# Transformer layer mixing stick-breaking attention, mLSTM and pooling, then gated FFN

A Trainium2 kernel in Tile, and a series of changes to it. Each change is traced through the code, then its result is given.

The kernel normalises 16 meta tokens and 256 input tokens, projects them in eleven column groups, and sends each projected block through `evac` to stick-breaking heads, mLSTM heads or pooling. Head work is written as Python generators, which `refill` moves from `queue` to `active` and `tick` advances between the matmuls of later groups; their temporaries share the `wa` slots of `wk` and the four `mx` PSUM banks. Large products split each fp32 operand into a high and a low part and accumulate three matmuls in PSUM. The mixed heads, held in `mixhi` and `mixlo`, then pass through the output projection, a residual add, a second norm and the gated FFN. Tile derives waits from the reads and writes in code order, and a tile takes over a slot only when the earlier tile there has been released.

## The inputs

The reference program's inputs, by name, type and shape:

~~~text
x: float32 [1, 256, 2048]
meta_tokens: float32 [16, 2048]
w_in: float32 [1, 2048, 5132]
ml_conv_w: float32 [1, 4, 768]
ml_igate_b: float32 [1, 6]
ml_fgate_b: float32 [1, 6]
pool_w: float32 [1, 4, 128, 128]
pool_scale: float32 [1, 4, 128]
w_out: float32 [1, 2048, 2048]
g_mix_pre: float32 [1, 2048]
g_mix_post: float32 [1, 2048]
g_ffn_pre: float32 [1, 2048]
g_ffn_post: float32 [1, 2048]
w_gate_up: float32 [1, 2048, 11264]
w_down: float32 [1, 5632, 2048]
~~~

## The kernel

This version passes the check below.

~~~python
import math
from collections import deque
from contextlib import ExitStack
import concourse.bass as bass
import concourse.tile as tile
from concourse import mybir
from concourse.masks import make_identity
from concourse._compat import with_exitstack
F32 = mybir.dt.float32
F32R = mybir.dt.float32r
AF = mybir.ActivationFunctionType
ALU = mybir.AluOpType
AX = mybir.AxisListType
PSUM = bass.MemoryType.PSUM
P = 128
D = 2048
KT = D // P
NMETA = 16
NT = 256
T = NMETA + NT
HID = 5632
NF = HID // P
EPS = 1e-6
NH = 6
WINDOWS = (2, 4, 8, 16)
OQ, OK, OV, OO, OG, OSQ, OSK, OSV, OP = 0, 384, 768, 1536, 2304, 2316, 3084, 3852, 4620
MB = 1024
NEG = -1.0e30
BIG = 3.0e38
@with_exitstack
def tile_hybrid_layer(
    ctx: ExitStack,
    tc: tile.TileContext,
    x: bass.AP,
    meta: bass.AP,
    w_in: bass.AP,
    conv_w: bass.AP,
    ig_b: bass.AP,
    fg_b: bass.AP,
    pool_w: bass.AP,
    pool_scale: bass.AP,
    w_out: bass.AP,
    g_mix_pre: bass.AP,
    g_mix_post: bass.AP,
    g_ffn_pre: bass.AP,
    g_ffn_post: bass.AP,
    w_gu: bass.AP,
    w_down: bass.AP,
    out: bass.AP,
):
    nc = tc.nc
    vec, act, pe, pool, sp = nc.vector, nc.scalar, nc.tensor, nc.gpsimd, nc.sync
    cst = ctx.enter_context(tc.tile_pool(name="cst", bufs=1))
    wp = ctx.enter_context(tc.tile_pool(name="wp", bufs=1))
    big = ctx.enter_context(tc.tile_pool(name="big", bufs=1))
    psa = ctx.enter_context(tc.tile_pool(name="psa", bufs=1, space=PSUM))
    psm = ctx.enter_context(tc.tile_pool(name="psm", bufs=4, space=PSUM))
    uid = [0]
    def nm(s):
        uid[0] += 1
        return f"{s}_{uid[0]}"
    def acc(i):
        return psa.tile([P, 512], F32, tag=f"acc{i}", name=nm("acc"))
    def mx():
        return psm.tile([P, 512], F32, tag="mx", name=nm("mx"))
    RAWB, HILOB = 3, 4
    def load(view, nk, w):
        raw = wp.tile([P, 2 * MB], F32, tag="raw", name=nm("raw"), bufs=RAWB)
        r = raw[:, : nk * w].rearrange("p (k c) -> p k c", c=w)
        sp.dma_start(out=r, in_=view)
        return r
    def split(r, nk, w):
        hi = wp.tile([P, MB], F32R, tag="hi", name=nm("hi"), bufs=HILOB)
        lo = wp.tile([P, MB], F32R, tag="lo", name=nm("lo"), bufs=HILOB)
        h = hi[:, : nk * w].rearrange("p (k c) -> p k c", c=w)
        l = lo[:, : nk * w].rearrange("p (k c) -> p k c", c=w)
        act.copy(out=h, in_=r)
        vec.tensor_tensor(out=l, in0=r, in1=h.bitcast(F32), op=ALU.subtract)
        return h, l
    def mm3(o, wh, wl, xh, xl, start, stop, **kw):
        pe.matmul(o, lhsT=wh, rhs=xh, start=start, stop=False, **kw)
        pe.matmul(o, lhsT=wh, rhs=xl, start=False, stop=False, **kw)
        pe.matmul(o, lhsT=wl, rhs=xh, start=False, stop=stop, **kw)
    ident = cst.tile([P, P], F32, name="ident")
    make_identity(nc, ident)
    ones = cst.tile([P, P], F32, name="ones")
    vec.memset(ones, 1.0)
    neghalf = cst.tile([P, 4], F32, name="neghalf")
    vec.memset(neghalf, -0.5)
    def inv_rms(dst, ss, n):
        vec.tensor_scalar(out=ss, in0=ss, scalar1=1.0 / D, scalar2=EPS, op0=ALU.mult, op1=ALU.add)
        pool.tensor_tensor(out=dst, in0=ss, in1=neghalf[: ss.shape[0], :n], op=ALU.pow)
    xhi = big.tile([P, KT * T], F32R, tag="xhi", name="xhi").rearrange("p (k t) -> p k t", t=T)
    xlo = big.tile([P, KT * T], F32R, tag="xlo", name="xlo").rearrange("p (k t) -> p k t", t=T)
    mixst = ExitStack()
    mp = mixst.enter_context(tc.tile_pool(name="mp", bufs=1))
    wk = mixst.enter_context(tc.tile_pool(name="wk", bufs=10))
    rows = mp.tile([60, P], F32, name="rows")
    act.dma_start(out=rows[0:16, :], in_=g_mix_pre.rearrange("o (a b) -> (o a) b", b=P))
    act.dma_start(out=rows[16:32, :], in_=g_ffn_pre.rearrange("o (a b) -> (o a) b", b=P))
    act.dma_start(out=rows[32:36, :], in_=pool_scale.rearrange("o g c -> (o g) c"))
    act.dma_start(out=rows[36:60, :], in_=conv_w.rearrange("o k (a b) -> (o k a) b", b=P))
    igb = mp.tile([NH, 1], F32, name="igb")
    act.dma_start(out=igb, in_=ig_b.rearrange("o h -> h o"))
    fgb = mp.tile([38, 1], F32, name="fgb")
    act.dma_start(out=fgb[32:38, :], in_=fg_b.rearrange("o h -> h o"))
    xin = big.tile([P, 2, D], F32, tag="mixhi", name="xin")
    mt = mp.tile([P, D], F32, tag="mt", name="mt")[:NMETA, :]
    x_v = x.rearrange("o (i p) d -> p (o i) d", p=P)
    def win_view(k0, nk, c0, w):
        return w_in[0, k0 * P : (k0 + nk) * P, c0 : c0 + w].rearrange("(k p) c -> p k c", p=P)
    chunks = []
    sp.dma_start(out=mt, in_=meta)
    for c in range(4):
        sp.dma_start(out=xin[:, :, c * 512 : (c + 1) * 512], in_=x_v[:, :, c * 512 : (c + 1) * 512])
        if c < 2:
            chunks.append(load(win_view(c * 4, 4, OG, 396), 4, 396))
    pw = mp.tile([P, 4, P], F32, name="pw")
    act.dma_start(out=pw, in_=pool_w[0].rearrange("g c d -> c g d"))
    tri = mp.tile([P, P], F32, name="tri")
    pool.memset(tri, 1.0)
    pool.affine_select(out=tri, in_=tri, compare_op=ALU.is_ge, fill=0.0, base=0,
                       pattern=[[-1, P]], channel_multiplier=1)
    SEG = ((0, 256, 0, NMETA), (256, 400, 112, 0), (400, 416, 240, 0))
    sbm = mp.tile([P, 416], F32, name="sbm")
    mlm = mp.tile([P, 416], F32, name="mlm")
    pool.memset(sbm, 0.0)
    pool.memset(mlm, 0.0)
    for a, b, _, base in SEG:
        pool.affine_select(out=sbm[:, a:b], in_=sbm[:, a:b], compare_op=ALU.is_gt, fill=NEG, base=base,
                           pattern=[[1, b - a]], channel_multiplier=-1)
        pool.affine_select(out=mlm[:, a:b], in_=mlm[:, a:b], compare_op=ALU.is_ge, fill=BIG, base=base,
                           pattern=[[1, b - a]], channel_multiplier=-1)
    sel = mp.tile([P, NH, P], F32, name="sel")
    pool.memset(sel, 1.0)
    pool.affine_select(out=sel, in_=sel, compare_op=ALU.is_equal, fill=0.0, base=0,
                       pattern=[[-1, NH], [0, P]], channel_multiplier=1)
    gw = big.tile([P, 2, KT, 64], F32R, tag="mixlo", name="gw")
    pool.memset(gw.bitcast(F32), 0.0)
    cols = cst.tile([P, 60], F32, name="cols")
    pc = mx()
    pe.transpose(pc[:, :60], rows, ident[:60, :60])
    vec.tensor_copy(out=cols, in_=pc[:, :60])
    C_GM, C_GF, C_PS, C_CW = 0, 16, 32, 36
    ssx = mp.tile([P, 3, 4], F32, name="ssx")
    vec.memset(ssx, 0.0)
    def x_piece(c):
        for i in range(2):
            jk = wk.tile([P, 512], F32, tag="jk", name=nm("jk"), bufs=2)
            act.activation(jk, xin[:, i, c * 512 : (c + 1) * 512], AF.Square, accum_out=ssx[:, i, c : c + 1])
        jk = wk.tile([P, 512], F32, tag="jk", name=nm("jk"), bufs=2)
        act.activation(jk[:NMETA], mt[:, c * 512 : (c + 1) * 512], AF.Square, accum_out=ssx[:NMETA, 2, c : c + 1])
    def x_trans(k):
        pt = mx()
        ks = slice(k * P, (k + 1) * P)
        pe.transpose(pt[:, 0:NMETA], mt[:, ks], ident[:NMETA, :NMETA])
        pe.transpose(pt[:, NMETA : NMETA + P], xin[:, 0, ks], ident)
        pe.transpose(pt[:, NMETA + P : T], xin[:, 1, ks], ident)
        g = cols[:, C_GM + k : C_GM + k + 1]
        act.activation(xhi[:, k, :], pt[:, :T], AF.Identity, scale=g)
        vec.scalar_tensor_tensor(out=xlo[:, k, :], in0=pt[:, :T], scalar=g, in1=xhi[:, k, :].bitcast(F32),
                                 op0=ALU.mult, op1=ALU.subtract)
    rb = mp.tile([P, T], F32, name="rb")
    def x_norm():
        s1 = mp.tile([P, 3], F32, name="s1")
        vec.tensor_reduce(out=s1, in_=ssx, axis=AX.X, op=ALU.add)
        r1 = mp.tile([P, 3], F32, name="r1")
        inv_rms(r1, s1, 3)
        pr = mx()
        for j, (a, b) in enumerate(((NMETA, NMETA + P), (NMETA + P, T), (0, NMETA))):
            n = b - a
            dg = wk.tile([P, P], F32, tag="wa", name=nm("dg"))
            vec.tensor_scalar(out=dg[:n, :n], in0=ident[:n, :n], scalar1=r1[:n, j : j + 1], scalar2=None, op0=ALU.mult)
            pe.matmul(pr[:, a:b], lhsT=ones[:n, :], rhs=dg[:n, :n], start=True, stop=True)
        vec.tensor_copy(out=rb, in_=pr[:, :T])
    sbq = [mp.tile([P, NT], F32, name=f"sbq{h}") for h in range(NH)]
    sbk = [mp.tile([P, 3 * P], F32, name=f"sbk{h}") for h in range(NH)]
    sbv = [mp.tile([P, 3, P], F32, name=f"sbv{h}") for h in range(NH)]
    mlq = [mp.tile([P, NT], F32, name=f"mlq{h}") for h in range(NH)]
    mlk = [mp.tile([P, 3 * P], F32, name=f"mlk{h}") for h in range(3)]
    mlv = [mp.tile([P, 3, P], F32, name=f"mlv{h}") for h in range(NH)]
    mlo = []
    for kk in sbk + mlk:
        pool.memset(kk[:, T:], 0.0)
    for qq in mlq:
        pool.memset(qq, 0.0)
    for vv in sbv + mlv:
        pool.memset(vv[:, 2, :], 0.0)
    mixt = {}
    def mix_tiles():
        if not mixt:
            for s in ("hi", "lo"):
                mixt[s] = big.tile([P, KT * NT], F32R, tag=f"mix{s}", name=f"mix{s}").rearrange(
                    "p (k t) -> p k t", t=NT)
        return mixt["hi"], mixt["lo"]
    def wtile(w=416):
        t = wk.tile([P, 416], F32, tag="wa", name=nm("wa"))
        return t[:, :w]
    M_r = mp.tile([P, T], F32, name="M_r")
    m_r = mp.tile([P, T], F32, name="m_r")
    pool.memset(M_r, 0.0)
    pool.memset(m_r, 0.0)
    ucol = mp.tile([P, 3, NH], F32, name="ucol")
    pool.memset(ucol, 0.0)
    def gates(pg):
        f = wtile(T)
        e = wtile(T)
        ig = wtile(T)
        b = wtile(T)
        F = slice(32, 38)
        vec.tensor_tensor(out=f[F], in0=pg[F, :T], in1=rb[F], op=ALU.mult)
        vec.tensor_scalar(out=f[F], in0=f[F], scalar1=fgb[F], scalar2=None, op0=ALU.add)
        act.activation(e[F], f[F], AF.Abs)
        act.activation(e[F], e[F], AF.Exp, scale=-1.0)
        act.activation(e[F], e[F], AF.Ln, bias=1.0)
        vec.scalar_tensor_tensor(out=f[F], in0=f[F], scalar=0.0, in1=e[F], op0=ALU.min, op1=ALU.subtract)
        act.copy(out=b[:NH], in_=f[F])
        vec.tensor_tensor(out=ig[:NH], in0=pg[:NH, :T], in1=rb[:NH], op=ALU.mult)
        vec.tensor_scalar(out=ig[:NH], in0=ig[:NH], scalar1=igb, scalar2=None, op0=ALU.add)
        cb = wtile(T)
        vec.tensor_tensor_scan(out=cb[:NH], data0=b[:NH], data1=b[:NH], initial=0.0, op0=ALU.add, op1=ALU.bypass)
        u = wtile(T)
        vec.tensor_tensor(out=u[:NH], in0=ig[:NH], in1=cb[:NH], op=ALU.subtract)
        vec.tensor_tensor_scan(out=M_r[:NH], data0=u[:NH], data1=u[:NH], initial=0.0, op0=ALU.max, op1=ALU.bypass)
        vec.tensor_tensor(out=m_r[:NH], in0=M_r[:NH], in1=cb[:NH], op=ALU.add)
        yield
        yield
        pu = mx()
        for j, (a, n) in enumerate(((0, P), (P, P), (2 * P, NMETA))):
            pe.transpose(pu[:n, j * 8 : j * 8 + NH], u[:NH, a : a + n], ident[:NH, :NH])
        for j, n in enumerate((P, P, NMETA)):
            vec.tensor_copy(out=ucol[:n, j, :], in_=pu[:n, j * 8 : j * 8 + NH])
    def vals(vt, dst):
        yield
        pv = mx()
        pe.transpose(pv[:, 0:P], vt[:, 0:P], ident)
        pe.transpose(pv[:, P : 2 * P], vt[:, P : 2 * P], ident)
        pe.transpose(pv[:NMETA, 2 * P : 3 * P], vt[:, 2 * P : T], ident)
        act.copy(out=dst[:, 0:2, :], in_=pv[:, 0 : 2 * P].rearrange("p (a b) -> p a b", b=P))
        vec.tensor_copy(out=dst[:NMETA, 2, :], in_=pv[:NMETA, 2 * P : 3 * P])
    def scores(k, q):
        pz = mx()
        pe.matmul(pz[:, 0:256], lhsT=k[:, 0:P], rhs=q, start=True, stop=True)
        pe.matmul(pz[:, 256:400], lhsT=k[:, P : 2 * P], rhs=q[:, 112:256], start=True, stop=True)
        pe.matmul(pz[:, 400:416], lhsT=k[:, 2 * P : 3 * P], rhs=q[:, 240:256], start=True, stop=True)
        return pz
    def weighted(po, v, w, start=True):
        pe.matmul(po, lhsT=v(0), rhs=w[:, 0:256], start=start, stop=False, skip_group_check=True)
        pe.matmul(po[:, 112:256], lhsT=v(1), rhs=w[:, 256:400], start=False, stop=False, skip_group_check=True)
        pe.matmul(po[:, 240:256], lhsT=v(2), rhs=w[:, 400:416], start=False, stop=True, skip_group_check=True)
    def stick(h):
        mhi, mlo_ = mix_tiles()
        pz = scores(sbk[h], sbq[h])
        zm = wtile()
        s = wtile()
        vec.tensor_tensor(out=zm, in0=pz[:, :416], in1=sbm, op=ALU.add)
        act.activation(s, zm, AF.Abs)
        act.activation(s, s, AF.Exp, scale=-1.0)
        act.activation(s, s, AF.Ln, bias=1.0)
        vec.scalar_tensor_tensor(out=s, in0=zm, scalar=0.0, in1=s, op0=ALU.max, op1=ALU.add)
        yield
        pr = mx()
        for o, wt, r, st, en in (((0, 256), tri, (0, 256), True, False), ((256, 400), tri, (256, 400), False, False),
                                 ((400, 416), tri, (400, 416), False, False), ((112, 256), ones, (256, 400), False, False),
                                 ((240, 256), ones, (400, 416), False, False), ((384, 400), ones, (400, 416), False, True)):
            pe.matmul(pr[:, o[0] : o[1]], lhsT=wt, rhs=s[:, r[0] : r[1]], start=st, stop=en, skip_group_check=True)
        vec.tensor_tensor(out=zm, in0=zm, in1=pr[:, :416], op=ALU.subtract)
        act.activation(zm, zm, AF.Exp)
        yield
        po = mx()
        v = sbv[h]
        weighted(po[:, :NT], lambda j: v[:, j, :], zm)
        act.copy(out=mhi[:, NH + h, :], in_=po[:, :NT])
        vec.tensor_tensor(out=mlo_[:, NH + h, :], in0=po[:, :NT], in1=mhi[:, NH + h, :].bitcast(F32), op=ALU.subtract)
    def conv(xp, cb, isk):
        t0 = 0 if isk else NMETA
        n = T - t0
        def w(k):
            c = C_CW + k * NH + cb
            return cols[:, c : c + 1]
        y = wtile(n)
        e = wtile(n)
        vec.tensor_scalar(out=y, in0=xp[:, t0 : t0 + n], scalar1=w(0), scalar2=None, op0=ALU.mult)
        for k in range(1, 4):
            vec.scalar_tensor_tensor(out=y, in0=xp[:, t0 + k : t0 + k + n], scalar=w(k), in1=y,
                                     op0=ALU.mult, op1=ALU.add)
        act.activation(e, y, AF.Exp, scale=-1.0)
        vec.tensor_scalar(out=e, in0=e, scalar1=1.0, scalar2=None, op0=ALU.add)
        vec.reciprocal(out=e, in_=e)
        if isk:
            vec.scalar_tensor_tensor(out=mlk[cb - 3][:, :T], in0=y, scalar=0.125, in1=e, op0=ALU.mult, op1=ALU.mult)
        else:
            for j in range(2):
                hs = slice(64 * j, 64 * j + 64)
                vec.tensor_tensor(out=mlq[2 * cb + j][hs], in0=y[hs], in1=e[hs], op=ALU.mult)
    def mlstm(h):
        mhi, mlo_ = mix_tiles()
        pb = mx()
        pe.matmul(pb[:, 0:NT], lhsT=sel[:, h, :], rhs=M_r[:, NMETA:], start=True, stop=True)
        pe.matmul(pb[:, NT : 2 * NT], lhsT=sel[:, h, :], rhs=m_r[:, NMETA:], start=True, stop=True)
        e = wtile()
        em = wtile(NT)
        for j, (a, b, t0, _) in enumerate(SEG):
            vec.scalar_tensor_tensor(out=e[:, a:b], in0=pb[:, t0:NT], scalar=ucol[:, j, h : h + 1], in1=mlm[:, a:b],
                                     op0=ALU.subtract, op1=ALU.max)
        act.activation(e, e, AF.Exp, scale=-1.0)
        act.activation(em, pb[:, NT : 2 * NT], AF.Exp, scale=-1.0)
        pz = scores(mlk[h // 2], mlq[h])
        vec.tensor_tensor(out=e, in0=pz[:, :416], in1=e, op=ALU.mult)
        yield
        pn = mx()
        v = mlv[h]
        weighted(pn[:, 0:NT], lambda j: v[:, j, :], e)
        weighted(pn[:, NT : 2 * NT], lambda j: ones, e, start=False)
        dn = wtile(NT)
        act.activation(dn, pn[:, NT : 2 * NT], AF.Abs)
        vec.tensor_tensor(out=dn, in0=dn, in1=em, op=ALU.max)
        vec.reciprocal(out=dn, in_=dn)
        vec.tensor_tensor(out=dn, in0=pn[:, 0:NT], in1=dn, op=ALU.mult)
        yield
        vec.tensor_tensor(out=dn, in0=dn, in1=mlo[h], op=ALU.mult)
        act.copy(out=mhi[:, h, :], in_=dn)
        vec.tensor_tensor(out=mlo_[:, h, :], in0=dn, in1=mhi[:, h, :].bitcast(F32), op=ALU.subtract)
    def pooling(g, u):
        mhi, mlo_ = mix_tiles()
        s = u
        n = 1
        lo = 0
        while n < WINDOWS[g]:
            s2 = wtile(T)
            lo += n
            vec.tensor_tensor(out=s2[:, lo:T], in0=s[:, lo:T], in1=s[:, lo - n : T - n], op=ALU.add)
            s = s2
            n *= 2
        y = wtile(NT)
        vec.scalar_tensor_tensor(out=y, in0=s[:, NMETA:T], scalar=1.0 / WINDOWS[g], in1=u[:, NMETA:T],
                                 op0=ALU.mult, op1=ALU.subtract)
        yield
        pp = mx()
        pe.matmul(pp[:, :NT], lhsT=pw[:, g, :], rhs=y, start=True, stop=True)
        sc = cols[:, C_PS + g : C_PS + g + 1]
        act.activation(mhi[:, 12 + g, :], pp[:, :NT], AF.Identity, scale=sc)
        vec.scalar_tensor_tensor(out=mlo_[:, 12 + g, :], in0=pp[:, :NT], scalar=sc,
                                 in1=mhi[:, 12 + g, :].bitcast(F32), op0=ALU.mult, op1=ALU.subtract)
    active = deque()
    def tick(n=2):
        for _ in range(min(n, len(active))):
            g = active.popleft()
            try:
                next(g)
                active.append(g)
            except StopIteration:
                pass
    queue = deque()
    def refill(n=3):
        while queue and len(active) < n:
            active.append(queue.popleft())
    seen = [0] * NH
    def ml_ready(i):
        seen[i] += 1
        if seen[i] == 2:
            queue.append(mlstm(i))
    QS = 1.0 / math.sqrt(128.0)
    def evac(kind, i, pt):
        r = slice(NMETA, T)
        if kind == "sbq":
            vec.scalar_tensor_tensor(out=sbq[i], in0=pt[:, :NT], scalar=QS, in1=rb[:, r], op0=ALU.mult, op1=ALU.mult)
        elif kind == "sbk":
            vec.tensor_tensor(out=sbk[i][:, :T], in0=pt[:, :T], in1=rb, op=ALU.mult)
        elif kind in ("sbv", "v"):
            vt = wtile(T)
            vec.tensor_tensor(out=vt, in0=pt[:, :T], in1=rb, op=ALU.mult)
            queue.append(vals(vt, (sbv if kind == "sbv" else mlv)[i]))
            if kind == "sbv":
                queue.append(stick(i))
            else:
                ml_ready(i)
        elif kind in ("q", "k"):
            xp = wtile(T + 3)
            vec.memset(xp[:, 0:3], 0.0)
            vec.tensor_tensor(out=xp[:, 3 : T + 3], in0=pt[:, :T], in1=rb, op=ALU.mult)
            conv(xp, i + (3 if kind == "k" else 0), kind == "k")
        elif kind == "o":
            if not mlo:
                sig = mp.tile([P, D], F32, tag="mt", name="sig")
                mlo.extend(sig[:, h * NT : (h + 1) * NT] for h in range(NH))
            vec.tensor_tensor(out=mlo[i], in0=pt[:, :NT], in1=rb[:, r], op=ALU.mult)
            act.activation(mlo[i], mlo[i], AF.Exp, scale=-1.0)
            vec.tensor_scalar(out=mlo[i], in0=mlo[i], scalar1=1.0, scalar2=None, op0=ALU.add)
            vec.reciprocal(out=mlo[i], in_=mlo[i])
            ml_ready(i)
        elif kind == "pool":
            u = wtile(T)
            vec.tensor_tensor(out=u, in0=pt[:, :T], in1=rb, op=ALU.mult)
            queue.append(pooling(i, u))
    groups = [
        (OSQ, [("sbq", 0), ("sbq", 1), ("sbq", 2)]),
        (OSQ + 384, [("sbq", 3), ("sbq", 4), ("sbq", 5), ("sbk", 0)]),
        (OSK + 128, [("sbk", 1), ("sbk", 2), ("sbk", 3), ("sbk", 4)]),
        (OSK + 640, [("sbk", 5), ("sbv", 0), ("sbv", 1), ("sbv", 2)]),
        (OSV + 384, [("sbv", 3), ("sbv", 4), ("sbv", 5)]),
        (OQ, [("q", 0), ("q", 1), ("q", 2), ("k", 0)]),
        (OK + 128, [("k", 1), ("k", 2)]),
        (OV + 512, [("v", 4), ("v", 5), ("o", 0), ("o", 1)]),
        (OO + 256, [("o", 2), ("o", 3), ("o", 4), ("o", 5)]),
        (OV, [("v", 0), ("v", 1), ("v", 2), ("v", 3)]),
        (OP, [("pool", 0), ("pool", 1), ("pool", 2), ("pool", 3)]),
    ]
    def chunk_src(gi, c):
        c0, blocks = groups[gi]
        w = P * len(blocks)
        if gi == 0:
            if c < len(chunks):
                return chunks[c]
            return load(win_view(c * 4, 4, OG, 396), 4, 396)
        return load(win_view(c * 4, 4, c0, w), 4, w)
    for gi, (c0, blocks) in enumerate(groups):
        nb = len(blocks)
        w = P * nb
        accs = [acc(b) for b in range(nb)]
        pg = acc(3) if gi == 0 else None
        for c in range(4):
            if gi == 0:
                x_piece(c)
                for k in range(4 * c, 4 * c + 4):
                    x_trans(k)
            r = chunk_src(gi, c)
            subs = []
            for s in range(2):
                rs = r[:, 2 * s : 2 * s + 2]
                k0 = c * 4 + 2 * s
                if gi == 0:
                    gsrc = rs[:, :, 0:12].rearrange("p k (a b) -> p k a b", a=2)
                    dst = [gw[:, j, k0 : k0 + 2, :].rearrange("p k (a b) -> p k a b", a=2)[:, :, :, 0:6]
                           for j in range(2)]
                    for a in range(2):
                        act.copy(out=dst[0][:, :, a], in_=gsrc[:, :, a])
                        vec.tensor_tensor(out=dst[1][:, :, a], in0=gsrc[:, :, a], in1=dst[0][:, :, a].bitcast(F32),
                                          op=ALU.subtract)
                    rs = rs[:, :, 12:]
                subs.append((k0, split(rs, 2, w)))
            last = c == 3
            passes = [subs] if last else [[s] for s in subs]
            for ss in passes:
                for b, (kind, i) in enumerate(blocks):
                    real = kind in ("sbq", "o")
                    ts = slice(NMETA, T) if real else slice(0, T)
                    n = NT if real else T
                    for k0, (h, l) in ss:
                        for kk in range(2):
                            k = k0 + kk
                            bs = slice(b * P, (b + 1) * P)
                            mm3(accs[b][:, :n], h[:, kk, bs], l[:, kk, bs], xhi[:, k, ts], xlo[:, k, ts],
                                k == 0, k == KT - 1)
                    if last:
                        if gi == 0 and b == 0:
                            x_norm()
                        evac(kind, i, accs[b])
                if gi == 0:
                    for k0, _ in ss:
                        for k in (k0, k0 + 1):
                            mm3(pg[:38, :T], gw[:, 0, k, 0:38], gw[:, 1, k, 0:38], xhi[:, k, :], xlo[:, k, :],
                                k == 0, k == KT - 1)
                    if last:
                        queue.append(gates(pg))
                refill()
                tick()
    while queue or active:
        refill()
        tick()
    mhi, mlo_ = mix_tiles()
    mixst.close()
    fp = ctx.enter_context(tc.tile_pool(name="fp", bufs=1))
    fw = ctx.enter_context(tc.tile_pool(name="fw", bufs=4))
    h2 = fp.tile([P, 2, D], F32, name="h2")
    sp.dma_start(out=h2, in_=x_v)
    gpost = fp.tile([P, D], F32, tag="gpost", name="gmp")
    sp.dma_start(out=gpost, in_=g_mix_post.broadcast_to([P, D]))
    def ktile_product(wview, nk, half, accs, lhs, on_first, order=None):
        pend = []
        ks = order or list(range(nk))
        for ci in range(0, nk, 2):
            r = load(wview(ci, half), 2, 1024)
            for kk in range(2):
                pend.append((ci + kk, split(r[:, kk : kk + 1], 1, 1024)))
            tail = ci + 4 >= nk
            if tail and ci + 2 < nk:
                continue
            for i in range(2) if tail else (None,):
                for k, (h, l) in pend:
                    for ii in (range(2) if i is None else (i,)):
                        lh, ll = lhs(k, ii)
                        st, en = k == 0, k == nk - 1
                        for wpart, lpart, first, lastp in ((h, lh, True, False), (l, lh, False, False), (h, ll, False, True)):
                            for j in range(2):
                                pe.matmul(accs[ii][j], lhsT=lpart, rhs=wpart[:, 0, j * 512 : (j + 1) * 512],
                                          start=st and first, stop=en and lastp)
                if i is not None:
                    on_first(i)
            pend = []
    yg = fp.tile([P, 2, D], F32, tag="yg", name="yg")
    ssy = fp.tile([P, 2, 4], F32, name="ssy")
    def post_evac(half, accs, i, yt, gt, ss):
        for j in range(2):
            cb = 2 * half + j
            cs = slice(cb * 512, (cb + 1) * 512)
            jk = fw.tile([P, 512], F32, tag="jk", name=nm("jk"), bufs=2)
            act.activation(jk, accs[i][j], AF.Square, accum_out=ss[:, i, cb : cb + 1])
            vec.tensor_tensor(out=yt[:, i, cs], in0=accs[i][j], in1=gt[:, cs], op=ALU.mult)
    x2hi = x2lo = None
    ss2 = fp.tile([P, 2, 4], F32, name="ss2")
    mixorder = [NH + h for h in range(NH)] + list(range(NH)) + [12, 13, 14, 15]
    def wout_view(ci, half):
        k0 = mixorder[ci]
        return w_out[0, k0 * P : (k0 + 2) * P, half * 1024 : (half + 1) * 1024].rearrange("(k p) c -> p k c", p=P)
    def lhs_mix(k, i):
        kk = mixorder[k]
        ts = slice(i * P, (i + 1) * P)
        return mhi[:, kk, ts], mlo_[:, kk, ts]
    rr = fp.tile([P, 2, 2], F32, name="rr")
    def row_rms(ss, i, slot):
        s1 = fw.tile([P, 1], F32, tag="s1", name=nm("s1"))
        vec.tensor_reduce(out=s1, in_=ss[:, i, :], axis=AX.X, op=ALU.add)
        inv_rms(rr[:, slot, i : i + 1], s1, 1)
    for half in range(2):
        if half == 0:
            flat = [acc(b) for b in range(4)]
        else:
            flat = [mx() for _ in range(4)]
            x2hi = big.tile([P, KT * T], F32R, tag="xhi", name="x2hi")[:, : KT * NT].rearrange("p (k t) -> p k t", t=NT)
            x2lo = big.tile([P, KT * T], F32R, tag="xlo", name="x2lo")[:, : KT * NT].rearrange("p (k t) -> p k t", t=NT)
        accs = [flat[0:2], flat[2:4]]
        def done(i, half=half, accs=accs):
            post_evac(half, accs, i, yg, gpost, ssy)
            if half == 0:
                return
            row_rms(ssy, i, 0)
            ts = slice(i * P, (i + 1) * P)
            for cb in range(4):
                cs = slice(cb * 512, (cb + 1) * 512)
                vec.scalar_tensor_tensor(out=h2[:, i, cs], in0=yg[:, i, cs], scalar=rr[:, 0, i : i + 1],
                                         in1=h2[:, i, cs], op0=ALU.mult, op1=ALU.add)
                pt = acc(cb)
                for j in range(4):
                    k = cb * 4 + j
                    pe.transpose(pt[:, j * P : (j + 1) * P], h2[:, i, k * P : (k + 1) * P], ident)
                for j in range(4):
                    k = cb * 4 + j
                    g = cols[:, C_GF + k : C_GF + k + 1]
                    act.activation(x2hi[:, k, ts], pt[:, j * P : (j + 1) * P], AF.Identity, scale=g)
                    vec.scalar_tensor_tensor(out=x2lo[:, k, ts], in0=pt[:, j * P : (j + 1) * P], scalar=g,
                                             in1=x2hi[:, k, ts].bitcast(F32), op0=ALU.mult, op1=ALU.subtract)
                jk = fw.tile([P, 512], F32, tag="jk", name=nm("jk"), bufs=2)
                act.activation(jk, h2[:, i, cs], AF.Square, accum_out=ss2[:, i, cb : cb + 1])
        ktile_product(wout_view, KT, half, accs, lhs_mix, done)
    rb2 = fp.tile([P, NT], F32, name="rb2")
    def norm2():
        for i in range(2):
            row_rms(ss2, i, 1)
        pr = acc(3)
        for i in range(2):
            dg = fw.tile([P, P], F32, tag="dg", name=nm("dg"), bufs=2)
            vec.tensor_scalar(out=dg, in0=ident, scalar1=rr[:, 1, i : i + 1], scalar2=None, op0=ALU.mult)
            pe.matmul(pr[:, i * P : (i + 1) * P], lhsT=ones, rhs=dg, start=True, stop=True)
        vec.tensor_copy(out=rb2, in_=pr[:, :NT])
    ha = big.tile([P, 16, NT], F32, tag="mixhi", name="ha")
    hb = big.tile([P, 16, NT], F32, tag="mixlo", name="hb")
    hc = fp.tile([P, 12, NT], F32, name="hc")
    def hid(f):
        return ha[:, f, :] if f < 16 else hb[:, f - 16, :] if f < 32 else hc[:, f - 32, :]
    def gu_view(k0, c0):
        return w_gu[0, k0 * P : (k0 + 4) * P, c0 : c0 + 512].rearrange("(k p) c -> p k c", p=P)
    for gi in range(11):
        banks = [mx() for _ in range(4)] if gi % 2 == 0 else [acc(b) for b in range(4)]
        for c in range(4):
            for s in range(2):
                r = load(gu_view(c * 4, s * HID + gi * 512), 4, 512)
                subs = [(c * 4 + 2 * j, split(r[:, 2 * j : 2 * j + 2], 2, 512)) for j in range(2)]
                last = c == 3
                kmajor = gi == 0 and c == 0
                its = []
                if kmajor:
                    its = [(k0, kk, h, l, b) for k0, (h, l) in subs for kk in range(2) for b in range(4)]
                elif last:
                    its = [(k0, kk, h, l, b) for b in range(4) for k0, (h, l) in subs for kk in range(2)]
                else:
                    its = [(k0, kk, h, l, b) for k0, (h, l) in subs for b in range(4) for kk in range(2)]
                for k0, kk, h, l, b in its:
                    k = k0 + kk
                    bs = slice(b * P, (b + 1) * P)
                    mm3(banks[b][:, s * NT : (s + 1) * NT], h[:, kk, bs], l[:, kk, bs], x2hi[:, k, :], x2lo[:, k, :],
                        k == 0 and s == 0, k == KT - 1, skip_group_check=True)
                    if last and s == 1 and k == KT - 1:
                        f = gi * 4 + b
                        t1 = fw.tile([P, NT], F32, tag="t1", name=nm("t1"))
                        t2 = fw.tile([P, NT], F32, tag="t2", name=nm("t2"))
                        vec.tensor_tensor(out=t1, in0=banks[b][:, :NT], in1=rb2, op=ALU.mult)
                        act.activation(t1, t1, AF.Silu)
                        vec.tensor_tensor(out=t2, in0=banks[b][:, NT:], in1=rb2, op=ALU.mult)
                        vec.tensor_tensor(out=hid(f), in0=t1, in1=t2, op=ALU.mult)
            if gi == 0 and c == 0:
                norm2()
    gpost2 = fp.tile([P, D], F32, tag="gpost", name="gfp")
    sp.dma_start(out=gpost2, in_=g_ffn_post.broadcast_to([P, D]))
    yg2 = fp.tile([P, 2, D], F32, tag="yg", name="yg2")
    ssz = fp.tile([P, 2, 4], F32, name="ssz")
    def wd_view(ci, half):
        return w_down[0, ci * P : (ci + 2) * P, half * 1024 : (half + 1) * 1024].rearrange("(k p) c -> p k c", p=P)
    out_v = out.rearrange("o (i p) d -> p (o i) d", p=P)
    for half in range(2):
        flat = [acc(b) for b in range(4)] if half == 0 else [mx() for _ in range(4)]
        accs = [flat[0:2], flat[2:4]]
        hl = {}
        def lhs_h(k, i, hl=hl):
            if k not in hl:
                hh = fw.tile([P, NT], F32R, tag="hh", name=nm("hh"), bufs=6)
                hlo = fw.tile([P, NT], F32R, tag="hl", name=nm("hl"), bufs=6)
                act.copy(out=hh, in_=hid(k))
                vec.tensor_tensor(out=hlo, in0=hid(k), in1=hh.bitcast(F32), op=ALU.subtract)
                hl[k] = (hh, hlo)
            ts = slice(i * P, (i + 1) * P)
            return hl[k][0][:, ts], hl[k][1][:, ts]
        def done2(i, half=half, accs=accs):
            post_evac(half, accs, i, yg2, gpost2, ssz)
            if half == 0:
                return
            row_rms(ssz, i, 0)
            for cb in range(4):
                cs = slice(cb * 512, (cb + 1) * 512)
                vec.scalar_tensor_tensor(out=yg2[:, i, cs], in0=yg2[:, i, cs], scalar=rr[:, 0, i : i + 1],
                                         in1=h2[:, i, cs], op0=ALU.mult, op1=ALU.add)
                sp.dma_start(out=out_v[:, i, cs], in_=yg2[:, i, cs])
        ktile_product(wd_view, NF, half, accs, lhs_h, done2)
_INS = ['x', 'meta_tokens', 'w_in', 'ml_conv_w', 'ml_igate_b', 'ml_fgate_b', 'pool_w', 'pool_scale', 'w_out',
        'g_mix_pre', 'g_mix_post', 'g_ffn_pre', 'g_ffn_post', 'w_gate_up', 'w_down']
_OUTS = [((1, 256, 2048), 'float32')]
def kernel(**inputs):
    import numpy as _np
    import concourse.bacc as _bacc
    import concourse.tile as _tile
    from concourse import mybir as _mybir
    from concourse.bass_utils import run_bass_kernel_spmd as _run
    nc = _bacc.Bacc("TRN2", target_bir_lowering=False, num_devices=1)
    arrays, args = {}, []
    for name in _INS:
        a = _np.ascontiguousarray(inputs[name])
        arrays[f"in_{name}_dram"] = a
        args.append(nc.dram_tensor(f"in_{name}_dram", a.shape, _mybir.dt.from_np(a.dtype), kind="ExternalInput").ap())
    for i, (shape, dtype) in enumerate(_OUTS):
        dt = _mybir.dt.from_np(_np.dtype(dtype))
        args.append(nc.dram_tensor(f"out_{i}_dram", shape, dt, kind="ExternalOutput").ap())
    with _tile.TileContext(nc) as tc:
        tile_hybrid_layer(tc, *args)
    r = _run(nc, [arrays], core_ids=[0])
    got = tuple(r.results[0][f"out_{i}_dram"] for i in range(len(_OUTS)))
    return got[0]
~~~

## The check

Each version is built for the chip and then run in the instruction-level simulator with its race detector on. The run must end, and the outputs must be finite and agree with the reference within bounds. A version can fail by a data race (a PSUM bank conflict among them), a semaphore race, a deadlock, NaN or inf, wrong values, a read of memory that it has not written, or a refusal by the build. The simulator fills memory that was never written with NaN and refuses most reads of bytes that still belong to an earlier tile. Tile gives a tile its slot at its first write; tiles of one tag take their slots in the order in which the code first writes them, while other ready work may be reordered; a deadlock over slots is found when the kernel is built.

## Change 1, to the kernel above

~~~diff
--- before.py
+++ after.py
@@ -8,6 +8,7 @@
 from concourse._compat import with_exitstack
 F32 = mybir.dt.float32
 F32R = mybir.dt.float32r
+BF16 = mybir.dt.bfloat16
 AF = mybir.ActivationFunctionType
 ALU = mybir.AluOpType
 AX = mybir.AxisListType
@@ -94,7 +95,7 @@
     xlo = big.tile([P, KT * T], F32R, tag="xlo", name="xlo").rearrange("p (k t) -> p k t", t=T)
     mixst = ExitStack()
     mp = mixst.enter_context(tc.tile_pool(name="mp", bufs=1))
-    wk = mixst.enter_context(tc.tile_pool(name="wk", bufs=10))
+    wk = mixst.enter_context(tc.tile_pool(name="wk", bufs=13))
     rows = mp.tile([60, P], F32, name="rows")
     act.dma_start(out=rows[0:16, :], in_=g_mix_pre.rearrange("o (a b) -> (o a) b", b=P))
     act.dma_start(out=rows[16:32, :], in_=g_ffn_pre.rearrange("o (a b) -> (o a) b", b=P))
@@ -131,10 +132,6 @@
                            pattern=[[1, b - a]], channel_multiplier=-1)
         pool.affine_select(out=mlm[:, a:b], in_=mlm[:, a:b], compare_op=ALU.is_ge, fill=BIG, base=base,
                            pattern=[[1, b - a]], channel_multiplier=-1)
-    sel = mp.tile([P, NH, P], F32, name="sel")
-    pool.memset(sel, 1.0)
-    pool.affine_select(out=sel, in_=sel, compare_op=ALU.is_equal, fill=0.0, base=0,
-                       pattern=[[-1, NH], [0, P]], channel_multiplier=1)
     gw = big.tile([P, 2, KT, 64], F32R, tag="mixlo", name="gw")
     pool.memset(gw.bitcast(F32), 0.0)
     cols = cst.tile([P, 60], F32, name="cols")
@@ -146,9 +143,9 @@
     vec.memset(ssx, 0.0)
     def x_piece(c):
         for i in range(2):
-            jk = wk.tile([P, 512], F32, tag="jk", name=nm("jk"), bufs=2)
+            jk = wk.tile([P, 512], BF16, tag="jk", name=nm("jk"), bufs=1)
             act.activation(jk, xin[:, i, c * 512 : (c + 1) * 512], AF.Square, accum_out=ssx[:, i, c : c + 1])
-        jk = wk.tile([P, 512], F32, tag="jk", name=nm("jk"), bufs=2)
+        jk = wk.tile([P, 512], BF16, tag="jk", name=nm("jk"), bufs=1)
         act.activation(jk[:NMETA], mt[:, c * 512 : (c + 1) * 512], AF.Square, accum_out=ssx[:NMETA, 2, c : c + 1])
     def x_trans(k):
         pt = mx()
@@ -296,8 +293,8 @@
     def mlstm(h):
         mhi, mlo_ = mix_tiles()
         pb = mx()
-        pe.matmul(pb[:, 0:NT], lhsT=sel[:, h, :], rhs=M_r[:, NMETA:], start=True, stop=True)
-        pe.matmul(pb[:, NT : 2 * NT], lhsT=sel[:, h, :], rhs=m_r[:, NMETA:], start=True, stop=True)
+        pe.matmul(pb[:, 0:NT], lhsT=ident[:, h : h + 1].broadcast_to([P, P]), rhs=M_r[:, NMETA:], start=True, stop=True)
+        pe.matmul(pb[:, NT : 2 * NT], lhsT=ident[:, h : h + 1].broadcast_to([P, P]), rhs=m_r[:, NMETA:], start=True, stop=True)
         e = wtile()
         em = wtile(NT)
         for j, (a, b, t0, _) in enumerate(SEG):
@@ -343,7 +340,7 @@
         vec.scalar_tensor_tensor(out=mlo_[:, 12 + g, :], in0=pp[:, :NT], scalar=sc,
                                  in1=mhi[:, 12 + g, :].bitcast(F32), op0=ALU.mult, op1=ALU.subtract)
     active = deque()
-    def tick(n=2):
+    def tick(n=3):
         for _ in range(min(n, len(active))):
             g = active.popleft()
             try:
@@ -352,7 +349,7 @@
             except StopIteration:
                 pass
     queue = deque()
-    def refill(n=3):
+    def refill(n=8):
         while queue and len(active) < n:
             active.append(queue.popleft())
     seen = [0] * NH
@@ -504,7 +501,7 @@
         for j in range(2):
             cb = 2 * half + j
             cs = slice(cb * 512, (cb + 1) * 512)
-            jk = fw.tile([P, 512], F32, tag="jk", name=nm("jk"), bufs=2)
+            jk = fw.tile([P, 512], BF16, tag="jk", name=nm("jk"), bufs=1)
             act.activation(jk, accs[i][j], AF.Square, accum_out=ss[:, i, cb : cb + 1])
             vec.tensor_tensor(out=yt[:, i, cs], in0=accs[i][j], in1=gt[:, cs], op=ALU.mult)
     x2hi = x2lo = None
@@ -550,7 +547,7 @@
                     act.activation(x2hi[:, k, ts], pt[:, j * P : (j + 1) * P], AF.Identity, scale=g)
                     vec.scalar_tensor_tensor(out=x2lo[:, k, ts], in0=pt[:, j * P : (j + 1) * P], scalar=g,
                                              in1=x2hi[:, k, ts].bitcast(F32), op0=ALU.mult, op1=ALU.subtract)
-                jk = fw.tile([P, 512], F32, tag="jk", name=nm("jk"), bufs=2)
+                jk = fw.tile([P, 512], BF16, tag="jk", name=nm("jk"), bufs=1)
                 act.activation(jk, h2[:, i, cs], AF.Square, accum_out=ss2[:, i, cb : cb + 1])
         ktile_product(wout_view, KT, half, accs, lhs_mix, done)
     rb2 = fp.tile([P, NT], F32, name="rb2")
~~~

The change removes `sel` in favour of broadcast columns of `ident`, makes the `jk` tiles single-buffered bfloat16, raises `wk` to 13 buffers, and raises the defaults of `tick` to 3 and `refill` to 8. Two things are to be checked: whether `ident[:, h : h + 1].broadcast_to([P, P])` supplies the values `sel[:, h, :]` held, and whether thirteen `wa` slots cover every tile that unfinished generators hold.

`sel` was filled with 1.0 and kept by `ALU.is_equal` only where partition minus `h` is 0, so `sel[:, h, :]` is 1 on partition h and 0 elsewhere. `ident[:, h : h + 1]` holds 1 on partition h and 0 on the other 127, and the broadcast repeats that element along the free dimension only. The operand values are identical.

Each group calls `tick` seven times. After `groups[9]` eight generators are active and four `vt` tiles are live. In the third tick `mlstm(3)` takes its first step before `vals(0)` takes its second: 4 `vt` tiles plus four pairs of `e` and `em` make 12, the peak. `stick` reaches 3 + 6 = 9, `gates` 6 and `pooling` 6, so thirteen slots cover them all. `vals` enters `queue` ahead of its `stick` or `mlstm`, and both deques serve from the left and append at the right, so its second step writes `sbv` or `mlv` before the other generator reads it.

All four `jk` sites now say `bufs=1`, and nothing reads `jk`. The Trainium skill, "ScalarE activation tables: per-element evaluation and per-set limits", has the accumulator add fp32 results, so the bfloat16 type of `jk` does not change `accum_out`. Per partition, `wk` gains 4992 bytes of `wa` and loses 3072 of `jk`, while `sel` returns 3072.

Verdict: it passes the check.

Result: the version passed the check.

## Change 2, to the kernel above

~~~diff
--- before.py
+++ after.py
@@ -182,10 +182,6 @@
     mlo = []
     for kk in sbk + mlk:
         pool.memset(kk[:, T:], 0.0)
-    for qq in mlq:
-        pool.memset(qq, 0.0)
-    for vv in sbv + mlv:
-        pool.memset(vv[:, 2, :], 0.0)
     mixt = {}
     def mix_tiles():
         if not mixt:
~~~

The change deletes the memsets that zero the `mlq` tiles and block 2 of every `sbv` and `mlv` tile. Two things are to be checked: whether each `mlq[h]` holds zeros in the 64 partitions that `conv` does not write when `scores` reads it, and whether all 128 partitions of `v(2)` hold finite, written data when `weighted` reads them.

`conv` writes `mlq[2 * cb + j][hs]`, where `hs` spans 64 partitions, and with the memset gone it is the only writer. `scores(mlk[h // 2], mlq[h])` contracts over all 128 partitions, because one `mlk` tile carries the keys of two heads. The other 64 partitions are never written, so this place is broken. Its first reader is an `mlstm`, first queued in `groups[8]`, when `("o", 4)` raises `seen[4]` to 2.

`vals` writes `dst[:, 0:2, :]` on 128 partitions but `dst[:NMETA, 2, :]` on 16. Partitions 16 to 127 of block 2 now have no writer. `weighted` passes `v(2)`, that is `v[:, 2, :]` on all 128 partitions, as `lhsT` of its third matmul.

`groups[3]` queues `vals` and `stick` for head 0, five groups before any `mlstm`, so this fault is met first. The third step of `stick(0)` reads `sbv[0]` with 112 partitions of block 2 unwritten. The weights there are zero, but zero times NaN is NaN, and in `mlq` leftover bytes would enter the scores directly.

Verdict: it reads memory that it has not written, or goes out of bounds.

Result: the version read memory that it had not written, or went out of bounds.

~~~text
RuntimeError: Attempt to read data for sbuf tensor sbv0_158 (id: 39) accessed memory that's partially uninitialized
~~~

## Change 3, on top of change 1

~~~diff
--- before.py
+++ after.py
@@ -95,7 +95,7 @@
     xlo = big.tile([P, KT * T], F32R, tag="xlo", name="xlo").rearrange("p (k t) -> p k t", t=T)
     mixst = ExitStack()
     mp = mixst.enter_context(tc.tile_pool(name="mp", bufs=1))
-    wk = mixst.enter_context(tc.tile_pool(name="wk", bufs=13))
+    wk = mixst.enter_context(tc.tile_pool(name="wk", bufs=10))
     rows = mp.tile([60, P], F32, name="rows")
     act.dma_start(out=rows[0:16, :], in_=g_mix_pre.rearrange("o (a b) -> (o a) b", b=P))
     act.dma_start(out=rows[16:32, :], in_=g_ffn_pre.rearrange("o (a b) -> (o a) b", b=P))
~~~

The change lowers the `wk` pool's default buffer count from 13 to 10, leaving `refill` at eight active generators and `tick` at three steps. Two things are to be checked: whether ten `wa` slots cover the tiles that `stick`, `mlstm` and `pooling` hold across their yields, and whether each `wa` tile that `evac` writes gets a slot without waiting on a reader issued later.

After `groups[3]`, three `vt` tiles and three pairs of `zm` and `s` are live together, 9 of 10 slots; `pooling` peaks at 6. After `groups[9]`, four `vt` tiles and three pairs of `e` and `em` fill all ten slots when `mlstm(3)` takes its first step, so its `e` and `em` wait. What frees slots next needs no `wa` slot: `vals(0)` transposes its `vt`, `weighted` in `mlstm(0)` reads its `e`, and `vals(1)` transposes its `vt`. These serve `e`, `em` and then the `dn` of `mlstm(0)`. Of the four `mx` banks, `pb` and `pz` of `mlstm(3)` hold two, `pn` holds one, and the two `pv` tiles use the last in turn. That work is ready and may be moved ahead, so no circle closes.

Between two `evac` rounds lie seven ticks, or up to 21 steps. The largest load, after `groups[9]`, is 4 × 2 + 4 × 3 = 20 steps, of which the seventh tick takes the last two. Every reader of an earlier `wa` tile therefore precedes the next round in the code, and a round holds at most four tiles.

Verdict: it passes the check.

Result: the version passed the check.

## Change 4, to the kernel above

~~~diff
--- before.py
+++ after.py
@@ -388,7 +388,6 @@
             act.activation(mlo[i], mlo[i], AF.Exp, scale=-1.0)
             vec.tensor_scalar(out=mlo[i], in0=mlo[i], scalar1=1.0, scalar2=None, op0=ALU.add)
             vec.reciprocal(out=mlo[i], in_=mlo[i])
-            ml_ready(i)
         elif kind == "pool":
             u = wtile(T)
             vec.tensor_tensor(out=u, in0=pt[:, :T], in1=rb, op=ALU.mult)
@@ -400,10 +399,10 @@
         (OSK + 640, [("sbk", 5), ("sbv", 0), ("sbv", 1), ("sbv", 2)]),
         (OSV + 384, [("sbv", 3), ("sbv", 4), ("sbv", 5)]),
         (OQ, [("q", 0), ("q", 1), ("q", 2), ("k", 0)]),
-        (OK + 128, [("k", 1), ("k", 2)]),
-        (OV + 512, [("v", 4), ("v", 5), ("o", 0), ("o", 1)]),
-        (OO + 256, [("o", 2), ("o", 3), ("o", 4), ("o", 5)]),
-        (OV, [("v", 0), ("v", 1), ("v", 2), ("v", 3)]),
+        (OK + 128, [("k", 1), ("k", 2), ("v", 0), ("v", 1)]),
+        (OV + 256, [("v", 2), ("v", 3), ("v", 4), ("v", 5)]),
+        (OO, [("o", 0), ("o", 1), ("o", 2), ("o", 3)]),
+        (OO + 512, [("o", 4), ("o", 5)]),
         (OP, [("pool", 0), ("pool", 1), ("pool", 2), ("pool", 3)]),
     ]
     def chunk_src(gi, c):
@@ -589,7 +588,7 @@
                     k = k0 + kk
                     bs = slice(b * P, (b + 1) * P)
                     mm3(banks[b][:, s * NT : (s + 1) * NT], h[:, kk, bs], l[:, kk, bs], x2hi[:, k, :], x2lo[:, k, :],
-                        k == 0 and s == 0, k == KT - 1, skip_group_check=True)
+                        k == 0, k == KT - 1)
                     if last and s == 1 and k == KT - 1:
                         f = gi * 4 + b
                         t1 = fw.tile([P, NT], F32, tag="t1", name=nm("t1"))
~~~

The change regroups the `v` and `o` column blocks, drops `ml_ready(i)` from the `o` branch, and gives each gate/up matmul half its own start flag at `k == 0`. Two things are to be checked: whether `mlstm(h)` is queued for every head so that `mhi[:, h, :]` is written, and whether partial sums in `banks[b][:, :NT]` survive the start of the second half.

`ml_ready(i)` queues `mlstm(i)` only at `if seen[i] == 2:`. With the call gone from the `o` branch, the one left is in the `v` branch, which runs once per head. Each `seen[i]` ends at 1, no `mlstm` is ever queued, and `mhi[:, 0:6, :]` has no writer; `stick` fills blocks 6 to 11 and `pooling` fills 12 to 15. The regrouped columns themselves are contiguous and correct.

In the output projection, `mixorder[6]` is 0, so at k = 6 `lhs_mix` hands `mhi[:, 0, ts]` to the matmul. `mixhi` took the single `mixhi` slot from `xin`, both 16 KiB per partition, so those bytes still belong to `xin`. The read breaks there; a chip would multiply old input.

The gate/up halves hold a second fault. At c = 0 the start for s = 1 clears the written bits of the whole 2 KiB bank (the Trainium skill, "PSUM — Partial Sum Buffer"), so at c = 1 the first half overwrites its sums for k = 0 to 3. This loop consumes `x2hi`, which comes from the output projection, so the first fault is met first.

Verdict: it reads memory that it has not written, or goes out of bounds.

Result: the version read memory that it had not written, or went out of bounds.

~~~text
RuntimeError: Attempt to read data for sbuf tensor mixhi_1364 (id: 167) accessed memory that's potentially conflicting with
  - xin_96 (line 107, id: 14)
~~~
